# A change to a kernel

A Trainium2 kernel in raw Bass. Each change is traced through the code before it is run; then its result is given, and at the end why.

## The inputs

From the reference program:

~~~python
D_MODEL = 1024
BATCH = 1
SEQ = 256
DEPTH = 1
DEC_BATCH = 8
DEC_SEQ = 1
PAST_LEN = 2048
PAGE_SIZE = 128
D_CONV = D_MODEL
CONV_W = 3
D_SSM = D_MODEL
SSM_H = 16
SSM_GROUPS = D_SSM // SSM_H
STATE_N = 64
DT_MIN = 0.001
DT_MAX = 0.1
N_EXPERTS = 64
TOP_K = 8
N_ROUTE_GROUPS = 8
TOPK_GROUPS = 4
D_EXPERT = 256
D_SHARED = 256
ROUTED_SCALE = 2.5
LN_EPS = 1e-5
ALPHA = (2.0 * DEPTH) ** 0.25
BETA = (8.0 * DEPTH) ** -0.25
D_IN = 3 * D_CONV + D_SSM + 2 * D_MODEL
kernel_name = "hybrid_shortconv_s5_moe_decode_step"
F32 = jnp.float32
~~~

The reference program's inputs, by name, type and shape:

~~~text
x_prompt: float32 [1, 256, 1024]
x_sample: float32 [8, 1, 1024]
state_conv: float32 [1, 8, 2, 1024]
state_ssm_re: float32 [1, 8, 64, 64]
state_ssm_im: float32 [1, 8, 64, 64]
w_in: float32 [1, 1024, 6144]
b_in: float32 [1, 6144]
conv_w: float32 [1, 3, 1024]
w_conv_out: float32 [1, 1024, 1024]
a_re: float32 [1, 64, 64]
a_im: float32 [1, 64, 64]
log_dt: float32 [1, 64]
ssm_b_re: float32 [1, 64, 64, 16]
ssm_b_im: float32 [1, 64, 64, 16]
ssm_c_re: float32 [1, 64, 16, 64]
ssm_c_im: float32 [1, 64, 16, 64]
ssm_d: float32 [1, 1024]
w_glu: float32 [1, 1024, 1024]
b_glu: float32 [1, 1024]
w_ssm_out: float32 [1, 1024, 1024]
w_o: float32 [1, 1024, 1024]
ln1_g: float32 [1, 1024]
ln1_b: float32 [1, 1024]
w_router: float32 [1, 1024, 64]
router_bias: float32 [1, 64]
w_gate: float32 [1, 64, 1024, 256]
w_up: float32 [1, 64, 1024, 256]
w_down: float32 [1, 64, 256, 1024]
ws_gate: float32 [1, 1024, 256]
ws_up: float32 [1, 1024, 256]
ws_down: float32 [1, 256, 1024]
ln2_g: float32 [1, 1024]
ln2_b: float32 [1, 1024]
~~~

## The kernel

This version passes the check below. Parts that the changes do not touch are left out, as marked.

~~~python
from contextlib import ExitStack
import numpy as np
import concourse.bass as bass
from concourse import mybir
ALU = mybir.AluOpType
ACT = mybir.ActivationFunctionType
AX = mybir.AxisListType
F32 = mybir.dt.float32
I32 = mybir.dt.int32
P = 128
D = 1024
KC = D // P
LP = 256
NS = 8
T = LP + NS
G, H, N = 64, 16, 64
NT = G * N // P
PB = P // 32
# ... lines 19 to 22 left out
HC = KC // 2
E = 64
F = 256
FC = F // P
TOPK, RG, TOPG = 8, 8, 4
EG = E // RG
ROUTED_SCALE = 2.5
EPS = 1e-5
ALPHA = 2.0 ** 0.25
TC = 3
US, CG, XC, BG, GA, GB, CONV, GLU, SSM, OUT = (i * KC for i in range(10))
STRIPS = 10 * KC
RING = 4
# ... lines 36 to 39 left out
V_BIN = 0
V_BGLU = V_BIN + 6 * KC
V_CW = V_BGLU + KC
V_D = V_CW + 3 * KC
V_LN = V_D + KC
V_ARE = V_LN + 4 * KC
# ... lines 46 to 48 left out
NV = V_RB + E
# ... lines 50 to 53 left out
GONE = -1e30
class Steps:
    def __init__(self, eng, sem):
        self.eng, self.sem, self.n = eng, sem, 0
    def did(self, ins):
        ins.then_inc(self.sem, 1)
        self.n += 1
        return self.n
    def settle(self):
        self.eng.wait_ge(self.sem, self.n)
def build(nc, x_t, w_front, vecs, b_sm, c_sm, h0, conv_state, w_router, w_gu, w_dn,
          o_y, o_conv_p, o_conv_s, o_ssm_p, o_ssm_s):
    with ExitStack() as ctx:
        def sb(name, shape, dt=F32):
            return ctx.enter_context(nc.sbuf_tensor(name, shape, dt))
        def sem(name):
            return ctx.enter_context(nc.semaphore(name))
        def carve(flat, *shapes):
            at, out = 0, []
            for shape in shapes:
                n = int(np.prod(shape))
                names = "abcd"[:len(shape)]
                v = flat[:, at:at + n].rearrange(f"p ({' '.join(names)}) -> p {' '.join(names)}", **{m: k for m, k in zip(names, shape)})
                out.append(v)
                at += n
            assert at <= flat.shape[1], (at, flat.shape)
            return out
        SL = 64
        SLOTS = 4
        PAIRS = E // 2
# ... lines 84 to 89 stand in the diff
        tri = sb("tri", [P, P])
        mu = sb("mu", [P, 3, T])
        sml = sb("sml", [P, 24, NT])
        cst = sb("cst", [P, KC, 2, NS])
        rounds = sb("rounds", [P, 1], I32)
        idx = sb("idx", [P, 2], mybir.dt.uint32)
        xT = sb("xT", [P, KC, T])
# ... lines 97 to 101 left out
        low = sb("low", [P, 6 * D])
        high = sb("high", [P, 2 * NT * T + 4096 + 2 * NT * SEG + NT * ROW + 2 * NT * 32 + 2 * NT * NS])
        b_in_sm, bb, bT = carve(low[:], (2, NT, 32), (2, NT, 32), (2, KC, P))
        gab, gbb = carve(low[:], (KC, T), (KC, T))
        xt, prod, cosT, sinT, decay, cS, h0s = carve(
# ... lines 107 to 123 stand in the diff
        slot_loaded = [sem(f"slot{i}_loaded") for i in range(RING)]
        strips_done = sem("strips_done")
        bank_free = [sem(f"bank{i}_free") for i in range(2)]
        ident_ready = sem("ident_ready")
        before_ready = sem("before_ready")
        scores_cleared = sem("scores_cleared")
        pool_own = sem("pool_own")
        dve_own = sem("dve_own")
# ... lines 132 to 144 left out
        y_ready_ssm = sem("ssm_out_ready")
        y_used = sem("ssm_out_used")
        z_ready = sem("z_ready")
        v_ready = sem("v_ready")
        u_ready = sem("u_ready")
        glu_ready = sem("glu_ready")
# ... lines 151 to 163 stand in the diff
        rows_stored = sem("rows_stored")
        picks_ready = sem("picks_ready")
        counted = sem("counted")
        lists_ready = sem("lists_ready")
        iotas_ready = sem("iotas_ready")
        gathers_cleared = sem("gathers_cleared")
        shared_gu = sem("shared_gu")
        shared_silu = sem("shared_silu")
        shared_h = sem("shared_h")
        shared_dn = sem("shared_dn")
        shared_used = sem("shared_used")
        gu_in = [sem(f"gu_slot{i}_loaded") for i in range(4)]
# ... lines 176 to 179 left out
        selected = sem("selected")
# ... lines 181 to 194 left out
        combined = sem("combined")
        added = sem("added")
        y_ready = sem("y_ready")
        stored = sem("stored")
        def over_segments(table, k):
            return table[:, UNIT * k:UNIT * k + UNIT].rearrange("p (o t) s -> p o t s", o=1).broadcast_to([P, NSEG, UNIT, SEG])
# ... lines 201 to 208 left out
        with nc.Block() as block:
            def n_rounds(eng):
                eng.wait_ge(lists_ready, 1)
                return eng.value_load(rounds[0:1, 0:1], min_val=1, max_val=5)
            @block.sync
            def _(sp):
                sp.dma_start(vec[:], vecs).then_inc(s_vec, 16)
                sp.dma_start(xT[:], x_t).then_inc(s_x, 16)
# ... lines 217 to 223 left out
                parts = [("gu", E, 3), ("dn", E, 3), ("gu", 0, 0), ("gu", 1, 1), ("dn", 0, 0), ("dn", 1, 1), ("gu", 2, 2), ("dn", 2, 2)]
                for n in range(RING, STRIPS):
# ... lines 226 to 232 left out
                    if n == GLU + 2:
                        sp.wait_ge(fin_ready, 3)
                        sp.dma_start(o_ssm_p, sml[:, 18:20]).then_inc(ssm_stored, 16)
                        sp.dma_start(o_ssm_s, h0s).then_inc(ssm_stored, 16)
                        sp.wait_ge(y_ready_ssm, KC)
                        sp.dma_start(wr, w_router).then_inc(router_loaded, 16)
                    if n > GLU + 2 and n % 2 == 0 and parts:
                        kind, e, s = parts.pop(0)
                        if kind == "gu":
                            sp.dma_start(gu[:, s], w_gu[e]).then_inc(gu_in[s], 16)
                        else:
                            sp.dma_start(dn[:, s], w_dn[e]).then_inc(dn_in[s], 16)
                for c in range(TC):
                    sp.wait_ge(xrow_ready, c + 1)
                    sp.dma_start(x_dram[c * P:c * P + tok[c]], xrow[0:tok[c], c]).then_inc(rows_stored, 16)
                sp.wait_ge(shared_gu, 2 * FC)
                sp.dma_start(gu[:, 3], w_gu[3]).then_inc(gu_in[3], 16)
                sp.wait_ge(shared_dn, KC)
                sp.dma_start(dn[:, 3], w_dn[3]).then_inc(dn_in[3], 16)
                R = n_rounds(sp)
                all_gathered = sp.snap(R * (16 * PAIRS // 2) + 16)
                with sp.Fori(1, R * (PAIRS // 2)) as q:
                    for pair in range(2):
                        sp.wait_ge(gu_done, q * 2 + (pair - 1))
                        for s in (2 * pair, 2 * pair + 1):
                            e = (q * SLOTS + s) % E
                            sp.dma_start(gu[:, s], w_gu[bass.ds(e, 1)].rearrange("o p f -> (o p) f")).then_inc(gu_in[s], 16)
                        sp.wait_ge(dn_done, q * 2 + (pair - 1))
                        for s in (2 * pair, 2 * pair + 1):
                            e = (q * SLOTS + s) % E
# ... lines 263 to 274 stand in the diff
                st.did(pool.memset(ones[:], 1.0))
                st.settle()
                pool.affine_select(out=ident[:], in_=ones[:], pattern=[[-1, P]], compare_op=ALU.is_equal,
                                   fill=0.0, base=0, channel_multiplier=1).then_inc(ident_ready, 1)
                pool.affine_select(out=tri[:], in_=ones[:], pattern=[[1, P]], compare_op=ALU.is_gt,
# ... lines 280 to 282 left out
                for k in range(UNITS):
                    pool.wait_ge(demod_done, k + 1)
                    pool.tensor_tensor(prompt_part(0, k), half_prod(k, 0), half_prod(k, 1), ALU.add)
                    pool.tensor_tensor(prompt_part(1, k), half_prod(k, 2), half_prod(k, 3), ALU.subtract).then_inc(xt_made, 1)
                for k in range(UNITS):
                    pool.wait_ge(rot_done, k + 1)
                    pool.tensor_tensor(prompt_part(0, k), half_prod(k, 0), half_prod(k, 1), ALU.subtract)
                    pool.tensor_tensor(prompt_part(1, k), half_prod(k, 2), half_prod(k, 3), ALU.add).then_inc(h_made, 1)
                pool.wait_ge(h_made, UNITS)
# ... lines 292 to 297 stand in the diff
                pool.memset(x_rows, 0.0).then_inc(gathers_cleared, 1)
                for b in range(2):
                    pool.wait_ge(bank_free[b], STRIPS // 2)
                pool.iota(iota, pattern=[[1, SL]], base=0, channel_multiplier=0, allow_small_or_imprecise_dtypes=True).then_inc(iotas_ready, 1)
                pool.iota(tokid, pattern=[[P, TC]], base=1, channel_multiplier=1, allow_small_or_imprecise_dtypes=True).then_inc(iotas_ready, 1)
                pool.wait_ge(stat_out, 2)
# ... lines 304 to 310 stand in the diff
                    pool.indirect_dma_start(x_rows[:, u], None, x_dram, bass.IndirectOffsetOnAxis(ap=idx[:, u:u + 1], axis=0),
                                            bounds_check=last_x, oob_is_err=False).then_inc(gathered[u], 16)
# ... lines 313 to 318 stand in the diff
                        pool.wait_ge(idx_ready, it + 3)
                        pool.wait_ge(turned, it + 1)
                        gather(u)
            @block.scalar
            def _(act):
                act.sem_inc(y_copied, 1)
                act.wait_ge(angles_ready, 1)
                act.activation(sml[:, 8:10], sml[:, 8:10], ACT.Sin).then_inc(sines_ready, 1)
                act.wait_ge(s_vec, 16)
                def projected(n, out, func):
                    act.wait_ge(strips_done, n + 1)
                    act.activation(out[:, n % KC], psum[:, 5 + n % 2, 0:T], func,
                                   bias=vec[:, V_BIN + n:V_BIN + n + 1]).then_inc(bank_free[n % 2], 1)
                for n in range(US, TURN_AT):
                    projected(n, us, ACT.Identity)
                act.wait_ge(bt_turned, 1)
                for r in range(2):
                    act.activation(bT[:, r].rearrange("p (a c) s -> p a (c s)", a=2), psum[:, 2 * r:2 * r + 2, :], ACT.Copy).then_inc(bt_ready, 1)
                for n in range(TURN_AT, CG):
                    projected(n, us, ACT.Identity)
                for n in range(CG, XC):
                    projected(n, cgb, ACT.Identity)
                for n in range(XC, BG):
                    projected(n, xcb, ACT.Identity)
                for n in range(BG, GA):
                    projected(n, bgb, ACT.Identity)
                for n in range(GA, GB):
                    projected(n, gab, ACT.Sigmoid)
                for n in range(GB, CONV):
                    projected(n, gbb, ACT.Sigmoid)
                act.wait_ge(y_used, KC)
                act.activation(us[:], us[:], ACT.Gelu_apprx_tanh).then_inc(z_ready, 1)
                for n in range(GLU, SSM):
# ... lines 352 to 369 stand in the diff
                    act.activation(xg[:, u].rearrange("p (b k) s -> p b (k s)", b=2), psum[:, 2:4], ACT.Copy).then_inc(xg_ready, 1)
                rows_in(0, 1)
                with act.Fori(0, R * (PAIRS // 2)) as q:
                    for u in range(2):
# ... lines 374 to 376 left out
                        act.activation(sil_sl, psum[:, GU_BANK, 0:F], ACT.Silu).then_inc(silu_done, 1)
                        act.wait_ge(h_turned, it + 1)
                        act.activation(hT_sl.rearrange("p f s -> p (f s)"), psum[:, 7, 0:FC * 2 * SL], ACT.Copy).then_inc(hT_ready, 1)
                        rows_in(1 - u, it + 2)
# ... lines 381 to 388 stand in the diff
                st = Steps(dve, dve_own)
                def do(ins):
                    st.did(ins)
                    st.settle()
                V = vec
                a_re, a_im, ldt = (V[:, c:c + NT] for c in (V_ARE, V_AIM, V_LDT))
                S_ = [sml[:, i] for i in range(24)]
# ... lines 396 to 419 left out
                st.did(dve.tensor_scalar(cos_, t2, -1.0, 1.5707963267948966, ALU.mult, ALU.add))
                st.settle()
                dve.sem_inc(angles_ready, 1)
# ... lines 423 to 437 left out
                do(dve.tensor_tensor(t2, t2, t3, ALU.subtract))
                do(dve.tensor_tensor(fi, t2, t0, ALU.mult))
                def wide(v, m):
                    return v.rearrange("p (t o) -> p t o", o=1).broadcast_to([P, NT, m])
# ... lines 442 to 444 left out
                frw, fiw = wide(fr, 32), wide(fi, 32)
# ... lines 446 to 484 left out
                def turned_back(k):
# ... lines 486 to 489 left out
                    for r in range(2):
# ... lines 491 to 494 left out
                        last = dve.tensor_tensor(half_prod(k, with_sin), x_in, sn, ALU.mult)
                        if r == 1:
                            last.then_inc(demod_done, 1)
# ... lines 498 to 526 left out
                for b in range(2):
                    dve.wait_ge(bank_free[b], BG // 2)
                dve.wait_ge(s_cst, 16)
                do(dve.tensor_tensor(cgb[:], cgb[:], xcb[:], ALU.mult))
                dve.sem_inc(u_ready, 1)
# ... lines 532 to 535 left out
                st.settle()
                for n in range(KC):
                    st.did(dve.scalar_tensor_tensor(xcb[:, n, 1:LP], cgb[:, n, 0:LP - 1], cw(1, n), xcb[:, n, 1:LP], ALU.mult, ALU.add))
                    st.did(dve.scalar_tensor_tensor(xcb[:, n, LP:T], cst[:, n, 1], cw(1, n), xcb[:, n, LP:T], ALU.mult, ALU.add))
                st.settle()
                for n in range(KC):
                    st.did(dve.scalar_tensor_tensor(xcb[:, n, 2:LP], cgb[:, n, 0:LP - 2], cw(0, n), xcb[:, n, 2:LP], ALU.mult, ALU.add))
                    st.did(dve.scalar_tensor_tensor(xcb[:, n, LP:T], cst[:, n, 0], cw(0, n), xcb[:, n, LP:T], ALU.mult, ALU.add))
                st.settle()
# ... lines 545 to 553 left out
                def skip_added(c):
                    dve.wait_ge(y_ready_ssm, c + 1)
# ... lines 556 to 561 left out
                for k in range(UNITS):
                    turned_forward(k)
                    if k == 7:
                        for b in range(2):
                            dve.wait_ge(bank_free[b], GA // 2)
                        do(dve.tensor_tensor(xcb[:], xcb[:], bgb[:], ALU.mult))
                        dve.sem_inc(v_ready, 1)
# ... lines 569 to 571 left out
                for b in range(2):
                    dve.wait_ge(bank_free[b], CONV // 2)
                for n in range(CONV, GLU):
                    dve.wait_ge(strips_done, n + 1)
                    dve.tensor_tensor(bgb[:, n % KC], psum[:, 5 + n % 2, 0:T], gab[:, n % KC], ALU.mult).then_inc(bank_free[n % 2], 1)
# ... lines 577 to 580 left out
                for n in range(GLU, SSM):
                    dve.wait_ge(bank_free[n % 2], n // 2 + 1)
                    dve.tensor_tensor(cgb[:, n % KC], us[:, n % KC], xcb[:, n % KC], ALU.mult).then_inc(glu_ready, 1)
                for n in range(SSM, OUT):
                    c_ = n % KC
                    dve.wait_ge(strips_done, n + 1)
                    dve.tensor_tensor(gbb[:, c_], psum[:, 5 + n % 2, 0:T], gbb[:, c_], ALU.mult).then_inc(bank_free[n % 2], 1)
                    dve.wait_ge(bank_free[n % 2], n // 2 + 1)
                    dve.tensor_tensor(bgb[:, c_], gbb[:, c_], bgb[:, c_], ALU.add).then_inc(m_ready, 1)
                for n in range(OUT, STRIPS):
                    dve.wait_ge(strips_done, n + 1)
                    dve.scalar_tensor_tensor(xcb[:, n % KC], xT[:, n % KC], ALPHA, psum[:, 5 + n % 2, 0:T], ALU.mult, ALU.add).then_inc(bank_free[n % 2], 1)
# ... lines 593 to 673 stand in the diff
                                      iota.rearrange("p (c j s) -> p c j s", c=1, j=1).broadcast_to([P, TC, 2, SL]),
                                      p2.rearrange("p c (j s) -> p c j s", s=1).broadcast_to([P, TC, 2, SL]), ALU.is_equal).then_inc(select_ready, 1)
                    dve.wait_ge(select_ready, nth)
                    dve.tensor_scalar(p2, p2, -float(SL), None, ALU.add).then_inc(shifted, 1)
                def indices(u, base):
                    for j in range(2):
                        h = slice(SL * j, SL * j + SL)
                        dve.tensor_copy(meta[h, u], psum[h, 6, 2 * j:2 * j + 2]).then_inc(dve_idx, 1)
                    dve.wait_ge(dve_idx, base + 2)
                    dve.tensor_scalar(dest[:, u], meta[:, u, 1:2], 0.0, BIG, ALU.is_equal, ALU.mult).then_inc(dve_idx, 1)
                    dve.wait_ge(dve_idx, base + 3)
# ... lines 685 to 695 stand in the diff
                dve.wait_ge(numbers_ready, 1)
                st.did(dve.memset(sw[:, 1], 0.0))
                st.did(dve.memset(y_rows[:, 1], 0.0))
                st.settle()
                dve.wait_ge(shared_used, KC)
                dve.sem_inc(sw_ready, 1)
                dve.sem_inc(added, 1)
                def add(n, first):
                    dve.wait_ge(combined, first + (n + 2))
                    dve.tensor_tensor(acc[:, n], acc[:, n], psum[:, SUM_BANKS[n % 3], 0:T], ALU.add).then_inc(added, 1)
                with dve.Fori(0, R * (PAIRS // 2)) as q:
                    for u in range(2):
                        it = q * 2 + u
                        dve.wait_ge(idx_ready, it + 1)
                        dve.tensor_scalar(sw[:, u], token_no, meta[:, u, 1:2], meta[:, u, 0:1], ALU.is_equal, ALU.mult).then_inc(sw_ready, 1)
# ... lines 711 to 713 left out
                        dve.wait_ge(added, it * KC + 1)
# ... lines 715 to 717 left out
                        dve.tensor_tensor(h_sl, sil_sl, psum[:, GU_BANK, F:2 * F], ALU.mult).then_inc(hx_ready, 1)
# ... lines 719 to 724 left out
                last = dve.snap(R * (PAIRS * KC))
                dve.wait_ge(added, last + 1)
                for n in range(KC):
                    add(n, last)
# ... lines 729 to 736 stand in the diff
                def strip(n, rhs, rhs_ready=None, between=None):
                    pe.wait_ge(slot_loaded[n % RING], 16 * (n // RING + 1))
                    if n >= 2:
                        pe.wait_ge(bank_free[n % 2], n // 2)
                    for k in range(KC):
                        if rhs_ready is not None:
                            pe.wait_ge(rhs_ready, k + 1)
                        ins = pe.matmul(psum[:, 5 + n % 2, 0:T], ring[:, n % RING, k], rhs[:, k], start=(k == 0), stop=(k == KC - 1))
                        if k == KC - 1:
                            ins.then_inc(strips_done, 1)
                        if between is not None:
                            between(k)
                def state_inputs(k, r):
                    c = UNIT * k // PB
                    if k % 2 == 0 and r == 0:
                        pe.wait_ge(bank_free[c % 2], c // 2 + 1)
                    if k:
                        pe.wait_ge(bx_used, 2 * (k - 1) + r + 1)
                    for j in range(UNIT):
                        i = (UNIT * k + j) % PB
                        rows = slice(32 * i, 32 * i + 32)
                        ins = pe.matmul(psum[:, 2 * r + j, 0:T], bT[rows, r, c, :], us[rows, c, :], start=True, stop=True)
                    ins.then_inc(bx_ready, 1)
                def outputs(c):
# ... lines 761 to 763 left out
                    for r in range(2):
                        for i in range(PB):
                            ins = pe.matmul(psum[32 * i:32 * i + 32, Y_BANK[c % 2], 0:T], cS[:, r, PB * c + i], xt[:, r, :, PB * c + i],
                                            start=(r == 0), stop=(r == 1))
                    ins.then_inc(y_ready_ssm, 1)
                for n in range(US, CG):
                    if n == TURN_AT:
                        pe.wait_ge(ident_ready, 1)
                        pe.wait_ge(bb_ready, 1)
                        for r in range(2):
                            for c in range(KC):
                                ins = pe.transpose(psum[:, 2 * r + c // 4, (c % 4) * P:(c % 4) * P + P],
                                                   bb[:, r, PB * c:PB * c + PB].rearrange("p t c -> p (t c)"), ident[:])
                        ins.then_inc(bt_turned, 1)
                    strip(n, xT)
                pe.wait_ge(bt_ready, 2)
                for n in range(CG, XC):
# ... lines 781 to 784 left out
                    strip(n, xT, between=inputs_between)
                pe.wait_ge(negc_ready, 1)
                for n in range(XC, CONV):
                    strip(n, xT)
# ... lines 789 to 794 left out
                        outputs(Y_AFTER.index(n))
                pe.wait_ge(z_ready, 1)
                for n in range(GLU, SSM):
# ... lines 798 to 832 stand in the diff
                        ins = pe.matmul(psum[:, 6, c * E:c * E + E], tri[:] if b == c else ones[:], pk[:, b], start=(b == 0), stop=(b == min(c, TC - 1)))
                ins.then_inc(counted, 1)
                def select(u, pair):
                    for c in range(TC):
                        ins = pe.matmul(psum[:, 6, 0:4], S[:, u, c], val[:, c, bass.ds(pair * 2, 2)].rearrange("p e v -> p (e v)"), start=(c == 0), stop=(c == TC - 1))
                    ins.then_inc(selected, 1)
                def turn(u):
# ... lines 840 to 847 stand in the diff
                    select(u, u)
                pe.wait_ge(shared_h, FC)
                pe.wait_ge(dn_in[3], 16)
                for n in range(KC):
                    if n > 1:
                        pe.wait_ge(shared_used, n - 1)
# ... lines 854 to 859 stand in the diff
                pe.sem_inc(combined, 1)
                def combine(u, first):
                    for n in range(KC):
                        if n > 2:
                            pe.wait_ge(added, first + (n - 1))
                        pe.matmul(psum[:, SUM_BANKS[n % 3], 0:T], y_rows[:, u, n * P:n * P + P], sw[:, u], start=True, stop=True).then_inc(combined, 1)
                with pe.Fori(0, R * (PAIRS // 2)) as q:
                    for u in range(2):
                        it = q * 2 + u
                        pe.wait_ge(xg_ready, it + 1)
                        for j in range(2):
                            s = 2 * u + j
                            pe.wait_ge(gu_in[s], q * 16 + (32 if s == 3 else 16))
                        for k in range(KC):
                            for j in range(2):
                                ins = pe.matmul(psum[SL * j:SL * j + SL, GU_BANK, :], xg[:, u, k, SL * j:SL * j + SL], gu[:, 2 * u + j, k],
                                                start=(k == 0), stop=(k == KC - 1))
                        ins.then_inc(gu_done, 1)
                        pe.wait_ge(y_copied, it + 1)
                        pe.wait_ge(sw_ready, it + 1)
                        combine(1 - u, it * KC)
                        pe.wait_ge(hx_ready, it + 2)
                        for f in range(FC):
                            ins = pe.transpose(psum[:, 7, f * P:f * P + P], h_sl[:, f * P:f * P + P], ident[:])
                        ins.then_inc(h_turned, 1)
# ... lines 885 to 893 left out
                        pe.wait_ge(added, it * KC + (KC + 1))
                        for h in range(2):
                            for f in range(FC):
                                for j in range(2):
                                    ins = pe.matmul(psum[SL * j:SL * j + SL, 4 + h, :], hT_sl[:, f, SL * j:SL * j + SL],
                                                    dn[:, 2 * u + j, f, h * 512:h * 512 + 512], start=(f == 0), stop=(f == FC - 1))
                        ins.then_inc(dn_done, 1)
                pairs = pe.snap(R * PAIRS)
# ... lines 902 to 912 stand in the diff
           ln1_g, ln1_b, w_router, router_bias, w_gate, w_up, w_down,
           ws_gate, ws_up, ws_down, ln2_g, ln2_b):
    import concourse.bacc as bacc
# ... lines 916 to 930 left out
    bin_ = chunks(a(b_in)[0].reshape(6, D)[order])
    dt = np.repeat(a(log_dt)[0][:, None], N, axis=1)
    rb = np.repeat(a(router_bias)[0][None, :], P, axis=0)
    vecs = np.concatenate([bin_.reshape(P, -1), chunks(b_glu[0]), chunks(conv_w[0]).reshape(P, -1), chunks(ssm_d[0]),
                           chunks(ln1_g[0]), chunks(ln1_b[0]), chunks(ln2_g[0]), chunks(ln2_b[0]),
                           by_state(a_re[0]), by_state(a_im[0]), by_state(dt), rb], axis=1)
# ... lines 937 to 949 left out
    def experts_out(w, n):
        return a(w).reshape(n, FC, P, D).transpose(0, 2, 1, 3).reshape(n, P, FC * D)
    arrays = {
# ... lines 953 to 959 left out
        "w_router": a(w_router)[0].reshape(KC, P, E).transpose(1, 0, 2),
        "w_gu": np.concatenate([experts_in(w_gate[0], w_up[0], E), experts_in(ws_gate[0], ws_up[0], 1)], axis=0),
        "w_dn": np.concatenate([experts_out(w_down[0], E), experts_out(ws_down[0], 1)], axis=0),
    }
    outs = {"o_y": (P, KC, T), "o_conv_p": (P, KC, 2), "o_conv_s": (P, KC, 2, NS), "o_ssm_p": (P, 2, NT), "o_ssm_s": (P, 2, NT, NS)}
# ... lines 965 to 981 left out
~~~

## The check

Each version is built for the chip and then run in the instruction-level simulator with its race detector on. The run must end, and the outputs must be finite and agree with the reference within bounds. A version can fail by a data race, a semaphore race, a deadlock, NaN or inf, wrong values, a read of memory that it has not written, or a refusal by the build. The simulator fills memory that was never written with NaN and refuses most reads of bytes that still belong to an earlier tile. The race detector takes semaphore waits and drains, with what follows from them, as order. Queue order serves between TensorE's matmuls and transposes, except in the row-tile case below; on another engine it does not order a compute instruction's write after an earlier compute instruction's read, whatever the distance. It also counts as data races, when nothing orders them, two engines on one PSUM bank and 32-partition quadrant, reads included; two matmuls from different row tiles of one tiling mode into one bank and quadrant; and two Pool instructions in which different Q7 cores both read or both write the same 16 partitions, the cores being counted from each operand's start partition. A wait on an engine's compute instruction covers its earlier compute instructions. Most reads of SBUF or PSUM bytes last written under another tensor's name are refused, padding included.

## Change 1, to the kernel above

~~~diff
--- before.py
+++ after.py
@@ -84,6 +84,8 @@
         BIG = float(1 << 20)
         GU_BANK = 0
         SUM_BANKS = (1, 4, 5)
+        MEAN_BANK, SQUARE_BANK = (4, 7), (7, 0)
+        SHARED_BANKS = (7, 4, 2, 3)
         vec = sb("vec", [P, NV])
         ident = sb("ident", [P, P])
         ones = sb("ones", [P, P])
@@ -107,17 +109,19 @@
             high[:], (2, NSEG, NT, ROW), (2, 4, UNIT * LP), (NT, SEG), (NT, SEG), (NT, ROW), (2, NT, 32), (2, NT, NS))
         x_rows, xg, y_rows = carve(low[:], (2, D), (2, KC, P), (2, D))
         gu, dn, xrow, wr = carve(high[:], (SLOTS, KC, 2 * F), (SLOTS, FC, D), (TC, D), (KC, E))
-        hT, sil, hT_sl, h_sl, sil_sl, scores, rt, top8, cmp, before = carve(
+        hT, sil, hT_sl, h_sl, sil_sl, scores, rt, top8, cmp, before, scores_t, logits_t = carve(
             ring[:].rearrange("p s k m -> p (s k m)"), (FC, T), (FC, T), (FC, 2 * SL), (F,), (F,),
-            (TC, E), (5, TC, E), (TC, RG, 8), (TC, RG, RG), (RG, RG))
-        val, pos, S, iota, pk, small = carve(xT[:].rearrange("p k t -> p (k t)"), (TC, E, 2), (TC, E), (2, TC, 2 * SL), (SL,), (TC, E), (64,))
+            (TC, E), (5, TC, E), (TC, RG, 8), (TC, RG, RG), (RG, RG), (TC * P,), (T,))
+        val, pos, S, iota, pk, small, group = carve(xT[:].rearrange("p k t -> p (k t)"), (TC, E, 2), (TC, E), (2, TC, 2 * SL), (SL,), (TC, E), (64,), (3, TC, RG))
         token_no, sw = carve(us[:].rearrange("p k t -> p (k t)"), (T,), (2, T))
+        wr_g = y_rows[:, 1, 0:KC * E].rearrange("p (k e) -> p k e", k=KC)
         meta, dest = carve(sml[:].rearrange("p a t -> p (a t)"), (2, 2), (2, 1))
         r_, x1, sq = xcb[:], cgb[:], us[:]
         acc = xcb[:]
         tok = [P, P, NS]
         x_dram = nc.dram_tensor("x_rows_dram", [T, D], F32, kind="Internal").ap()
         tokid = small[:, 0:TC]
+        router_bias = sml[0:E, 23, 0:1]
         psum = ctx.enter_context(nc.psum_tensor("banks", [P, 8, 512], F32))
         Y_BANK = (4, 7)
         s_vec, s_x, s_b, s_c, s_h0, s_cst = (sem(n) for n in ("vec_loaded", "x_loaded", "b_loaded", "c_loaded", "h0_loaded", "cst_loaded"))
@@ -151,13 +155,21 @@
         m_ready = sem("m_ready")
         conv_stored = sem("conv_stored")
         ssm_stored = sem("ssm_stored")
-        stat_in = sem("stat_in")
+        centered = sem("centered")
+        squared = sem("squared")
         stat_out = sem("stat_out")
         var_ready = sem("var_ready")
         std_ready = sem("std_ready")
         x1_ready = sem("x1_ready")
         logits_ready = sem("logits_ready")
         scores_ready = sem("scores_ready")
+        gained = sem("router_gained")
+        bias_out = sem("router_bias_out")
+        bias_ready = sem("router_bias_ready")
+        logits_scaled = sem("logits_scaled")
+        scores_turned = sem("scores_turned")
+        x1_scaled = sem("x1_scaled")
+        y_scaled = sem("y_scaled")
         router_loaded = sem("router_loaded")
         xrow_turned = sem("xrow_turned")
         xrow_ready = sem("xrow_ready")
@@ -263,12 +275,12 @@
                             sp.dma_start(dn[:, s], w_dn[bass.ds(e, 1)].rearrange("o p f -> (o p) f")).then_inc(dn_in[s], 16)
                 for u in range(2):
                     sp.wait_ge(gathered[u], all_gathered)
-                for h in range(2):
-                    sp.wait_ge(y_ready, HC * (h + 1))
-                    sp.dma_start(o_y[:, HC * h:HC * h + HC], x1[:, HC * h:HC * h + HC]).then_inc(stored, 16)
+                for h in range(KC // 2):
+                    sp.wait_ge(y_ready, 2 * h + 2)
+                    sp.dma_start(o_y[:, 2 * h:2 * h + 2], x1[:, 2 * h:2 * h + 2]).then_inc(stored, 16)
                 sp.wait_ge(conv_stored, 16 * 3)
                 sp.wait_ge(ssm_stored, 16 * 2)
-                sp.wait_ge(stored, 16 * 2)
+                sp.wait_ge(stored, 16 * (KC // 2))
             @block.gpsimd
             def _(pool):
                 st = Steps(pool, pool_own)
@@ -292,6 +304,10 @@
                 for r in range(2):
                     pool.tensor_copy(samples(h0s[:, r]), xt[:, r, :, :, SEG:ROW]).then_inc(fin_ready, 1)
                 pool.tensor_copy(sml[:, 18:20], xt[:, :, NSEG - 1, :, SEG - 1]).then_inc(fin_ready, 1)
+                pool.wait_ge(router_loaded, 16)
+                pool.wait_ge(y_ready_ssm, KC)
+                for k in range(KC):
+                    pool.tensor_scalar(wr_g[:, k], wr[:, k], vec[:, V_LN + k:V_LN + k + 1], None, ALU.mult).then_inc(gained, 1)
                 pool.wait_ge(strips_done, STRIPS)
                 pool.affine_select(out=before, in_=ones[:, 0:RG * RG].rearrange("p (g h) -> p g h", g=RG), pattern=[[1, RG], [-1, RG]],
                                    compare_op=ALU.is_gt, fill=0.0, base=0, channel_multiplier=0).then_inc(before_ready, 1)
@@ -304,7 +320,6 @@
                 pool.iota(token_no, pattern=[[1, T]], base=1, channel_multiplier=0, allow_small_or_imprecise_dtypes=True).then_inc(numbers_ready, 1)
                 pool.wait_ge(rows_stored, 16 * TC)
                 pool.wait_ge(gathers_cleared, 1)
-                R = n_rounds(pool)
                 last_x = pool.to_reg(T - 1)
                 def gather(u):
                     pool.sem_inc(rows_moved, 1)
@@ -313,6 +328,7 @@
                 for u in range(2):
                     pool.wait_ge(idx_ready, u + 1)
                     gather(u)
+                R = n_rounds(pool)
                 with pool.Fori(0, R * (PAIRS // 2)) as q:
                     for u in range(2):
                         it = q * 2 + u
@@ -352,18 +368,28 @@
                     act.wait_ge(strips_done, n + 1)
                     act.activation(xcb[:, n % KC], psum[:, 5 + n % 2, 0:T], ACT.Sigmoid,
                                    bias=vec[:, V_BGLU + n % KC:V_BGLU + n % KC + 1]).then_inc(bank_free[n % 2], 1)
-                act.wait_ge(var_ready, 1)
-                act.activation(mu[:, 1], mu[:, 1], ACT.Sqrt).then_inc(std_ready, 1)
+                def squares(nth, src):
+                    for n in range(KC):
+                        act.wait_ge(centered, nth * KC + n + 1)
+                        act.activation(sq[:, n], src[:, n], ACT.Square).then_inc(squared, 1)
+                    act.wait_ge(var_ready, nth + 1)
+                    act.activation(mu[:, 1], mu[:, 1], ACT.Sqrt).then_inc(std_ready, 1)
+                squares(0, r_)
+                act.wait_ge(bias_out, 1)
+                act.activation(router_bias, psum[0:E, 1, 0:1], ACT.Copy).then_inc(bias_ready, 1)
                 act.wait_ge(scores_cleared, 1)
-                act.wait_ge(logits_ready, TC)
-                for c in range(TC):
-                    act.activation(scores[0:tok[c], c], psum[0:tok[c], 7, c * E:c * E + E], ACT.Sigmoid).then_inc(scores_ready, 1)
+                act.wait_ge(bias_ready, 1)
+                act.wait_ge(logits_scaled, 1)
+                act.activation(scores_t[0:E, 0:T], logits_t[0:E], ACT.Sigmoid, bias=router_bias).then_inc(scores_ready, 1)
+                for n in range(KC):
+                    act.wait_ge(x1_scaled, n + 1)
+                    act.activation(x1[:, n], x1[:, n], ACT.Identity, bias=vec[:, V_LN + KC + n:V_LN + KC + n + 1]).then_inc(x1_ready, 1)
                 for c in range(TC):
                     act.wait_ge(xrow_turned, c + 1)
                     act.activation(xrow[0:tok[c], c], psum[0:tok[c], 2 * (c % 2):2 * (c % 2) + 2].rearrange("p b f -> p (b f)"), ACT.Copy).then_inc(xrow_ready, 1)
                 act.wait_ge(shared_gu, 2 * FC)
                 for f in range(FC):
-                    act.activation(sil[:, f], psum[:, f, 0:T], ACT.Silu).then_inc(shared_silu, 1)
+                    act.activation(sil[:, f], psum[:, SHARED_BANKS[f], 0:T], ACT.Silu).then_inc(shared_silu, 1)
                 R = n_rounds(act)
                 def rows_in(u, it):
                     act.wait_ge(turned, it)
@@ -381,8 +407,10 @@
                         act.wait_ge(dn_done, it + 1)
                         act.wait_ge(combined, it * KC + 1)
                         act.activation(y_rows[:, u], psum[:, 4:6].rearrange("p b f -> p (b f)"), ACT.Copy).then_inc(y_copied, 1)
-                act.wait_ge(var_ready, 2)
-                act.activation(mu[:, 1], mu[:, 1], ACT.Sqrt).then_inc(std_ready, 1)
+                squares(1, acc)
+                for n in range(KC):
+                    act.wait_ge(y_scaled, n + 1)
+                    act.activation(x1[:, n], x1[:, n], ACT.Identity, bias=vec[:, V_LN + 3 * KC + n:V_LN + 3 * KC + n + 1]).then_inc(y_ready, 1)
             @block.vector
             def _(dve):
                 dve.sem_inc(hx_ready, 1)
@@ -593,81 +621,72 @@
                 for b in range(2):
                     dve.wait_ge(bank_free[b], STRIPS // 2)
                 def norm(nth, src):
-                    wide = mu[:, 0:1].broadcast_to([P, KC, T])
                     dve.wait_ge(stat_out, 2 * nth + 1)
-                    do(dve.tensor_scalar(mu[:, 0], psum[:, 4, 0:T], 1.0 / D, None, ALU.mult))
-                    do(dve.tensor_tensor(src, src, wide, ALU.subtract))
-                    do(dve.tensor_tensor(sq[:], src, src, ALU.mult))
-                    dve.sem_inc(stat_in, 1)
+                    for n in range(KC):
+                        dve.scalar_tensor_tensor(src[:, n], psum[:, MEAN_BANK[nth], 0:T], -1.0 / D, src[:, n], ALU.mult, ALU.add).then_inc(centered, 1)
+                    dve.wait_ge(centered, KC * (nth + 1))
                     dve.wait_ge(stat_out, 2 * nth + 2)
-                    do(dve.tensor_scalar(mu[:, 0], psum[:, 4, 0:T], 1.0 / D, EPS, ALU.mult, ALU.add))
+                    do(dve.tensor_scalar(mu[:, 0], psum[:, SQUARE_BANK[nth], 0:T], 1.0 / D, EPS, ALU.mult, ALU.add))
                     do(dve.reciprocal(mu[:, 1], mu[:, 0]))
                     dve.sem_inc(var_ready, 1)
                     dve.wait_ge(std_ready, nth + 1)
-                    do(dve.tensor_tensor(mu[:, 2], mu[:, 1], mu[:, 1], ALU.mult))
-                    do(dve.tensor_tensor(mu[:, 2], mu[:, 2], mu[:, 0], ALU.mult))
-                    do(dve.tensor_scalar(mu[:, 2], mu[:, 2], -0.5, 1.5, ALU.mult, ALU.add))
-                    do(dve.tensor_tensor(mu[:, 0], mu[:, 2], mu[:, 1], ALU.mult))
-                    do(dve.tensor_tensor(src, src, wide, ALU.mult))
+                    do(dve.scalar_tensor_tensor(mu[:, 2], mu[:, 1], -0.5, mu[:, 0], ALU.mult, ALU.mult))
+                    do(dve.tensor_tensor(mu[:, 2], mu[:, 2], mu[:, 1], ALU.mult))
+                    do(dve.scalar_tensor_tensor(mu[:, 0], mu[:, 2], 1.5, mu[:, 1], ALU.add, ALU.mult))
+                biased, masked, left, picked, wts = (rt[:, i] for i in range(5))
+                gs, rank, cnt = (group[:, i] for i in range(3))
+                total, cm, over = small[:, 30:33], small[:, 33:34], small[:, 34:38]
+                dve.memset(scores_t, 0.5).then_inc(scores_cleared, 1)
+                dve.wait_ge(iotas_ready, 2)
+                st.did(dve.memset(pk, 0.0))
+                st.did(dve.tensor_copy(val[:, :, :, 1], tokid.rearrange("p (c o) -> p c o", o=1).broadcast_to([P, TC, E])))
                 norm(0, r_)
+                dve.wait_ge(logits_ready, 1)
+                dve.tensor_tensor(logits_t[0:E], psum[0:E, 0, 0:T], mu[0:E, 0], ALU.mult).then_inc(logits_scaled, 1)
                 for n in range(KC):
-                    st.did(dve.tensor_scalar(x1[:, n], r_[:, n], vec[:, V_LN + n:V_LN + n + 1], vec[:, V_LN + KC + n:V_LN + KC + n + 1], ALU.mult, ALU.add))
-                st.settle()
-                dve.sem_inc(x1_ready, 1)
-                biased, masked, left, picked, wts = (rt[:, i] for i in range(5))
-                gs, rank, cnt = (small[:, 6 + 8 * i:6 + 8 * i + 8] for i in range(3))
-                total, cm, over = small[:, 30:33], small[:, 33:34], small[:, 34:38]
-                dve.memset(scores, 0.5).then_inc(scores_cleared, 1)
-                dve.wait_ge(iotas_ready, 2)
-                do(dve.memset(pk, 0.0))
-                dve.wait_ge(scores_ready, TC)
+                    dve.scalar_tensor_tensor(x1[:, n], r_[:, n], vec[:, V_LN + n:V_LN + n + 1], mu[:, 0], ALU.mult, ALU.mult).then_inc(x1_scaled, 1)
+                dve.wait_ge(scores_turned, 1)
+                scores_in = psum[:, 5, 0:TC * E].rearrange("p (c e) -> p c e", c=TC)
                 rb = vec[:, V_RB:V_RB + E].rearrange("p (o e) -> p o e", o=1).broadcast_to([P, TC, E])
-                do(dve.tensor_tensor(biased, scores, rb, ALU.add))
+                st.did(dve.tensor_copy(scores, scores_in))
+                do(dve.tensor_tensor(biased, scores_in, rb, ALU.add))
                 for c in range(TC):
                     for g in range(RG):
                         st.did(dve.max(top8[:, c, g], biased[:, c, g * EG:g * EG + EG]))
                 st.settle()
                 dve.wait_ge(before_ready, 2)
+                do(dve.tensor_tensor(gs, top8[:, :, :, 0], top8[:, :, :, 1], ALU.add))
+                me = gs.rearrange("p c (g o) -> p c g o", o=1).broadcast_to([P, TC, RG, RG])
+                other = gs.rearrange("p c (o g) -> p c o g", o=1).broadcast_to([P, TC, RG, RG])
+                earlier = before.rearrange("p (o g) h -> p o g h", o=1).broadcast_to([P, TC, RG, RG])
+                do(dve.tensor_tensor(cmp, other, me, ALU.is_equal))
+                do(dve.tensor_tensor(cmp, cmp, earlier, ALU.mult))
+                do(dve.tensor_reduce(cnt, cmp, AX.X, ALU.add))
+                do(dve.tensor_tensor(cmp, other, me, ALU.is_gt))
+                do(dve.tensor_reduce(rank, cmp, AX.X, ALU.add))
+                do(dve.tensor_tensor(rank, rank, cnt, ALU.add))
+                do(dve.tensor_scalar(rank, rank, float(TOPG), GONE, ALU.is_ge, ALU.mult))
+                gm = rank.rearrange("p c (g o) -> p c g o", o=1).broadcast_to([P, TC, RG, EG])
+                do(dve.tensor_tensor(masked.rearrange("p c (g e) -> p c g e", g=RG), biased.rearrange("p c (g e) -> p c g e", g=RG), gm, ALU.add))
                 for c in range(TC):
-                    do(dve.tensor_tensor(gs, top8[:, c, :, 0], top8[:, c, :, 1], ALU.add))
-                    me = gs.rearrange("p (g o) -> p g o", o=1).broadcast_to([P, RG, RG])
-                    other = gs.rearrange("p (o g) -> p o g", o=1).broadcast_to([P, RG, RG])
-                    eq = cmp[:, c]
-                    do(dve.tensor_tensor(eq, other, me, ALU.is_equal))
-                    do(dve.tensor_tensor(eq, eq, before, ALU.mult))
-                    do(dve.tensor_reduce(cnt, eq, AX.X, ALU.add))
-                    do(dve.tensor_tensor(eq, other, me, ALU.is_gt))
-                    do(dve.tensor_reduce(rank, eq, AX.X, ALU.add))
-                    do(dve.tensor_tensor(rank, rank, cnt, ALU.add))
-                    do(dve.tensor_scalar(rank, rank, float(TOPG), None, ALU.is_lt))
-                    do(dve.tensor_scalar(rank, rank, -GONE, GONE, ALU.mult, ALU.add))
-                    gm = rank.rearrange("p (g o) -> p g o", o=1).broadcast_to([P, RG, EG])
-                    do(dve.tensor_tensor(masked[:, c].rearrange("p (g e) -> p g e", g=RG), biased[:, c].rearrange("p (g e) -> p g e", g=RG), gm, ALU.add))
-                    do(dve.max(top8[:, c, 0], masked[:, c]))
-                    do(dve.match_replace(left[:, c], top8[:, c, 0], masked[:, c], 3 * GONE))
+                    st.did(dve.max(top8[:, c, 0], masked[:, c]))
+                st.settle()
+                for c in range(TC):
+                    st.did(dve.match_replace(left[:, c], top8[:, c, 0], masked[:, c], 3 * GONE))
+                st.settle()
                 do(dve.tensor_tensor(picked, left, masked, ALU.not_equal))
                 st.did(dve.tensor_copy(pk[:, 0:2], picked[:, 0:2]))
                 st.did(dve.tensor_copy(pk[0:NS, 2], picked[0:NS, 2]))
                 st.settle()
                 dve.sem_inc(picks_ready, 1)
+                st.did(dve.tensor_scalar(left, pk, -1000.0, 1000.0, ALU.mult, ALU.add))
                 do(dve.tensor_tensor(wts, scores, picked, ALU.mult))
                 do(dve.tensor_reduce(total, wts, AX.X, ALU.add))
                 do(dve.reciprocal(total, total))
-                for c in range(TC):
-                    st.did(dve.tensor_scalar(val[:, c, :, 0], wts[:, c], total[:, c:c + 1], ROUTED_SCALE, ALU.mult, ALU.mult))
-                    st.did(dve.tensor_scalar(val[:, c, :, 1], pk[:, c], 0.0, tokid[:, c:c + 1], ALU.mult, ALU.add))
-                st.settle()
-                do(dve.tensor_scalar(left, pk, -1000.0, 1000.0, ALU.mult, ALU.add))
+                do(dve.tensor_scalar(total, total, ROUTED_SCALE, None, ALU.mult))
+                do(dve.tensor_tensor(val[:, :, :, 0], wts, total.rearrange("p (c o) -> p c o", o=1).broadcast_to([P, TC, E]), ALU.mult))
                 dve.wait_ge(counted, 1)
-                st.did(dve.tensor_tensor(pos, psum[:, 6, 0:TC * E].rearrange("p (c e) -> p c e", c=TC), left, ALU.add))
-                do(dve.tensor_reduce(cm, psum[:, 6, TC * E:TC * E + E], AX.X, ALU.max))
-                for i in range(4):
-                    st.did(dve.tensor_scalar(over[:, i:i + 1], cm, float(SL * (i + 1)), None, ALU.is_gt))
-                st.settle()
-                do(dve.tensor_reduce(cm, over, AX.X, ALU.add))
-                do(dve.tensor_scalar(rounds[:], cm, 1.0, None, ALU.add))
-                dve.sem_inc(lists_ready, 1)
-                R = n_rounds(dve)
+                do(dve.tensor_tensor(pos, psum[:, 6, 0:TC * E].rearrange("p (c e) -> p c e", c=TC), left, ALU.add))
                 def select(u, pair, nth):
                     p2 = pos[:, :, bass.ds(pair * 2, 2)]
                     dve.tensor_tensor(S[:, u].rearrange("p c (j s) -> p c j s", j=2),
@@ -685,11 +704,21 @@
                     dve.scalar_tensor_tensor(idx[:, u:u + 1], meta[:, u, 1:2], -1.0, dest[:, u], ALU.add, ALU.add).then_inc(idx_ready, 1)
                 for u in range(2):
                     select(u, u, u + 1)
+                do(dve.tensor_reduce(cm, psum[:, 6, TC * E:TC * E + E], AX.X, ALU.max))
+                for i in range(4):
+                    st.did(dve.tensor_scalar(over[:, i:i + 1], cm, float(SL * (i + 1)), None, ALU.is_gt))
+                st.settle()
+                do(dve.tensor_reduce(cm, over, AX.X, ALU.add))
+                do(dve.tensor_scalar(rounds[:], cm, 1.0, None, ALU.add))
+                dve.sem_inc(lists_ready, 1)
+                for u in range(2):
                     dve.wait_ge(selected, u + 1)
                     indices(u, 3 * u)
                 for f in range(FC):
                     dve.wait_ge(shared_silu, f + 1)
-                    dve.tensor_tensor(hT[:, f], sil[:, f], psum[:, FC + f, 0:T], ALU.mult).then_inc(shared_h, 1)
+                    dve.wait_ge(shared_gu, FC + f + 1)
+                    dve.tensor_tensor(hT[:, f], sil[:, f], psum[:, SHARED_BANKS[FC + f], 0:T], ALU.mult).then_inc(shared_h, 1)
+                R = n_rounds(dve)
                 for n in range(KC):
                     dve.wait_ge(shared_dn, n + 1)
                     dve.scalar_tensor_tensor(acc[:, n], x1[:, n], ALPHA, psum[:, 4 + n % 2, 0:T], ALU.mult, ALU.add).then_inc(shared_used, 1)
@@ -729,8 +758,7 @@
                 dve.wait_ge(added, last + (KC + 1))
                 norm(1, acc)
                 for n in range(KC):
-                    dve.tensor_scalar(x1[:, n], acc[:, n], vec[:, V_LN + 2 * KC + n:V_LN + 2 * KC + n + 1],
-                                      vec[:, V_LN + 3 * KC + n:V_LN + 3 * KC + n + 1], ALU.mult, ALU.add).then_inc(y_ready, 1)
+                    dve.scalar_tensor_tensor(x1[:, n], acc[:, n], vec[:, V_LN + 2 * KC + n:V_LN + 2 * KC + n + 1], mu[:, 0], ALU.mult, ALU.mult).then_inc(y_scaled, 1)
             @block.tensor
             def _(pe):
                 pe.wait_ge(s_x, 16)
@@ -798,35 +826,52 @@
                     strip(n, us)
                 for n in range(SSM, OUT):
                     strip(n, cgb, rhs_ready=glu_ready if n == SSM else None)
+                def column_sum(k, src, bank):
+                    return pe.matmul(psum[:, bank, 0:T], ones[:], src[:, k], start=(k == 0), stop=(k == KC - 1))
+                def sum_residual(k):
+                    pe.wait_ge(bank_free[(OUT + k) % 2], (OUT + k) // 2 + 1)
+                    return column_sum(k, r_, MEAN_BANK[0])
                 for n in range(OUT, STRIPS):
                     strip(n, bgb, rhs_ready=m_ready if n == OUT else None)
-                def column_sums(src):
+                    if n > OUT:
+                        sum_residual(n - 1 - OUT)
+                sum_residual(KC - 1).then_inc(stat_out, 1)
+                def sum_squares(nth):
                     for k in range(KC):
-                        ins = pe.matmul(psum[:, 4, 0:T], ones[:], src[:, k], start=(k == 0), stop=(k == KC - 1))
+                        pe.wait_ge(squared, nth * KC + k + 1)
+                        ins = column_sum(k, sq, SQUARE_BANK[nth])
                     ins.then_inc(stat_out, 1)
-                for b in range(2):
-                    pe.wait_ge(bank_free[b], STRIPS // 2)
-                column_sums(r_)
-                pe.wait_ge(stat_in, 1)
-                column_sums(sq)
-                pe.wait_ge(x1_ready, 1)
                 pe.wait_ge(router_loaded, 16)
-                for c in range(TC):
+                for k in range(KC):
+                    ins = pe.matmul(psum[0:E, 1, 0:1], wr[:, k], vec[:, V_LN + KC + k:V_LN + KC + k + 1], start=(k == 0), stop=(k == KC - 1))
+                ins.then_inc(bias_out, 1)
+                sum_squares(0)
+                pe.wait_ge(gained, KC)
+                for k in range(KC):
+                    ins = pe.matmul(psum[0:E, 0, 0:T], wr_g[:, k], r_[:, k], start=(k == 0), stop=(k == KC - 1))
+                ins.then_inc(logits_ready, 1)
+                def turn_scores():
+                    pe.wait_ge(scores_ready, 1)
+                    for c in range(TC):
+                        ins = pe.transpose(psum[:, 5, c * E:c * E + E], scores_t[0:E, c * P:c * P + P], ident[0:E, 0:E])
+                    ins.then_inc(scores_turned, 1)
+                def shared_in(f):
                     for k in range(KC):
-                        ins = pe.matmul(psum[0:tok[c], 7, c * E:c * E + E], x1[:, k, c * P:c * P + tok[c]], wr[:, k], start=(k == 0), stop=(k == KC - 1))
-                    ins.then_inc(logits_ready, 1)
+                        if f == 0:
+                            pe.wait_ge(x1_ready, k + 1)
+                            if k == KC // 2:
+                                turn_scores()
+                        ins = pe.matmul(psum[:, SHARED_BANKS[f], 0:T], gu[:, 3, k, f * P:f * P + P], x1[:, k], start=(k == 0), stop=(k == KC - 1))
+                    ins.then_inc(shared_gu, 1)
+                pe.wait_ge(gu_in[3], 16)
+                shared_in(0)
                 for c in range(TC):
                     if c == 2:
                         pe.wait_ge(xrow_ready, 1)
                     for k in range(KC):
                         ins = pe.transpose(psum[0:tok[c], 2 * (c % 2) + k // 4, (k % 4) * P:(k % 4) * P + P], x1[:, k, c * P:c * P + tok[c]], ident[:])
                     ins.then_inc(xrow_turned, 1)
-                pe.wait_ge(xrow_ready, TC)
-                pe.wait_ge(gu_in[3], 16)
-                for f in range(2 * FC):
-                    for k in range(KC):
-                        ins = pe.matmul(psum[:, f, 0:T], gu[:, 3, k, f * P:f * P + P], x1[:, k], start=(k == 0), stop=(k == KC - 1))
-                    ins.then_inc(shared_gu, 1)
+                shared_in(1)
                 pe.wait_ge(picks_ready, 1)
                 for c in range(TC + 1):
                     for b in range(min(c + 1, TC)):
@@ -840,8 +885,9 @@
                     for k in range(KC):
                         ins = pe.transpose(psum[:, 2 + k // 4, (k % 4) * P:(k % 4) * P + P], x_rows[:, u, k * P:k * P + P], ident[:])
                     ins.then_inc(turned, 1)
-                R = n_rounds(pe)
+                pe.wait_ge(xrow_ready, TC)
                 for u in range(2):
+                    shared_in(2 + u)
                     pe.wait_ge(select_ready, u + 1)
                     if u:
                         pe.wait_ge(idx_ready, u)
@@ -854,6 +900,7 @@
                     for f in range(FC):
                         ins = pe.matmul(psum[:, 4 + n % 2, 0:T], dn[:, 3, f, n * P:n * P + P], hT[:, f], start=(f == 0), stop=(f == FC - 1))
                     ins.then_inc(shared_dn, 1)
+                R = n_rounds(pe)
                 pe.wait_ge(gathered[0], 16)
                 turn(0)
                 pe.wait_ge(shared_used, KC)
@@ -902,11 +949,18 @@
                 last = pe.snap(R * (PAIRS * KC))
                 pe.wait_ge(y_copied, pairs + 1)
                 pe.wait_ge(sw_ready, pairs + 1)
-                combine(1, last)
-                pe.wait_ge(added, last + (KC + 1))
-                column_sums(acc)
-                pe.wait_ge(stat_in, 2)
-                column_sums(sq)
+                def sum_of_layer(k):
+                    pe.wait_ge(added, last + (k + 2))
+                    return column_sum(k, acc, MEAN_BANK[1])
+                for n in range(KC):
+                    if n > 2:
+                        pe.wait_ge(added, last + (n - 1))
+                    pe.matmul(psum[:, SUM_BANKS[n % 3], 0:T], y_rows[:, 1, n * P:n * P + P], sw[:, 1], start=True, stop=True).then_inc(combined, 1)
+                    if n > 1:
+                        sum_of_layer(n - 2)
+                sum_of_layer(KC - 2)
+                sum_of_layer(KC - 1).then_inc(stat_out, 1)
+                sum_squares(1)
 def kernel(x_prompt, x_sample, state_conv, state_ssm_re, state_ssm_im,
            w_in, b_in, conv_w, w_conv_out, a_re, a_im, log_dt,
            ssm_b_re, ssm_b_im, ssm_c_re, ssm_c_im, ssm_d, w_glu, b_glu, w_ssm_out, w_o,
~~~

### Trace

1. Hunks in order.
- Constants: `MEAN_BANK` (4,7), `SQUARE_BANK` (7,0), `SHARED_BANKS` (7,4,2,3).
- Carves: `scores_t`, `logits_t` in `ring`; `group` in `xT`; `wr_g` in `low` (`y_rows[:, 1, 0:512]`); `router_bias` in `sml[0:64, 23]`.
- Semaphores: `stat_in` goes, nine new ones come.
- SP: four output DMAs.
- Pool: `wr_g = wr * gain`; `n_rounds` later.
- ACT: squares, router bias from bank 1, sigmoid into `scores_t`, bias adds on `x1`, silu from banks 7 and 4.
- DVE: new `norm`, logits from bank 0, scores from bank 5, batched routing, memsets and `val` copy earlier, rounds later, `hT` from banks 2 and 3.
- PE: sums interleaved with the OUT strips, bias and logits matmuls, score transposes, `shared_in` spread out, final combine with `sum_of_layer`.

2. Is `wr_g` clear of live data in `low`? `y_rows` starts at 2048+2048 = 4096, so `wr_g` is [5120, 5632). `gab`, `gbb` end at 2·8·264 = 4224. `b_in_sm`, `bb`, `bT` take 2048 each, so `bT` is [4096, 6144) and overlaps. `bT` is read by `state_inputs`; Pool's write follows its `demod_done` and `rot_done` waits and `pool.wait_ge(y_ready_ssm, KC)`, which covers every earlier PE matmul. DVE's later `memset(y_rows[:, 1], 0.0)` follows `dve.wait_ge(logits_ready, 1)`. Both ends are ordered. The Pool operands all start at partition 0, and the gain in `vec` is an SBUF pointer scalar.

3. Does `dve.memset(scores_t, 0.5)` overrun strips still reading `ring`? It follows `dve.wait_ge(bank_free[b], STRIPS // 2)`, and each DVE read of strip n waited `strips_done >= n+1`, so strip 79 is done. `ring` holds 4·8·128 = 4096; the carve uses 528+528+256+256+256+192+960+192+192+64+384+264 = 4072, which fits.

4. `pk`, `val` and `group` lie in `xT`, last read by DVE in the OUT loop; the same `bank_free` waits of 40 cover those reads. The carve is 384+192+768+64+192+64+72 = 1736 of 2112. `tokid` is read after `iotas_ready >= 2`. The two `st.did` are settled inside `norm`.

5. `sum_residual(k)`: k=0 waits `bank_free[0] >= 72//2+1 = 37`, the count after strip 72 is consumed; k=7 waits `bank_free[1] >= 40`. Bank 4 was last read for the SSM outputs, covered through `y_used`, `z_ready`. Strips use banks 5 and 6, so their `start` leaves bank 4's bits alone. The sum is sound.

6. Norm 0. DVE reads bank 4 after `stat_out >= 1`; ACT squares after `centered`; PE sums into bank 7 after `squared`. `sq` is `us`, read by DVE in the GLU loop, covered by `centered`. With y = `mu[:, 1]`, v = `mu[:, 0]`: (-0.5·y·v·y + 1.5)·y is the same Newton step as before. The logits matmul reads centred `r_` after `squared >= 8`, and `r_` is no longer scaled in place. Logits = rstd·(Wg·r) + W·b.

7. Bank 1: PE writes the bias, ACT reads after `bias_out`. The xrow transposes for c=0 write banks 0 and 1 after `x1_ready >= 8`, an ACT count later than the bias copy, and through `x1_scaled` later than DVE's read of bank 0. `router_bias` overlaps neither `sml[:, 18:20]` nor `meta`, `dest` at the start of `sml`.

8. `turn_scores` writes bank 5 at k=4 inside the bank 7 group, a different bank. `scores_ready` comes from ACT before its `x1` adds and does not need PE past the logits, so no cycle. Columns 264 to 383 of `scores_t` hold the memset 0.5, so all 128 partitions of bank 5 are finite. Bank 7 was read by DVE for the variance before `x1_scaled`, which `x1_ready` carries to `shared_in(0)`. `shared_in(1)` writes bank 4, whose DVE readers came earlier still.

9. Routing: rank >= 4 gives `GONE`, otherwise 0 (or -0), the same mask as the two old lines. `left` is rewritten after `picked` was settled. `cmp` has shape (TC, RG, RG), fitting the batched form.

10. Bank 6, first select. The old code reduced the counts `psum[:, 6, TC*E:TC*E+E]` before `lists_ready`, and PE's `R = n_rounds(pe)` waited on it before any `select`. Both pieces moved. New DVE order: `pos` from bank 6; `select(0,0,1)` increments `select_ready` to 1; `select(1,1,2)` to 2; then `do(dve.tensor_reduce(cm, psum[:, 6, TC * E:TC * E + E], AX.X, ALU.max))`, a read of bank 6 columns 192 to 255 on all partitions.

11. PE order for u=0: `pe.wait_ge(xrow_ready, TC)`, `shared_in(2)`, `pe.wait_ge(select_ready, 1)`, then `select(0, 0)` writes `psum[:, 6, 0:4]` on all partitions. Is this write ordered against the reduce? PE's last waits on DVE up to here are `picks_ready` and `select_ready >= 1`, both incremented before the reduce. `xrow_ready` is an ACT count that does not pass through it. So the write need not follow the read.

12. Must the read follow the write? DVE's last waits before the reduce are `counted >= 1` on PE, and `dve_own` and `select_ready` on itself; `dve.wait_ge(selected, u + 1)` now stands in a second loop, after `lists_ready`. `counted` precedes `select(0, 0)` on PE. Neither direction has an edge. The Trainium skill, PSUM — Partial Sum Buffer, states that two engines on one bank and quadrant collide even at disjoint columns, and the check counts this as a data race. It needs no particular schedule: the missing order is in the code.

13. For u=1, PE waits `idx_ready >= 1`, which DVE raises after the reduce, so only the first select is exposed. No deadlock: `selected` 1 needs `select_ready` 1 and earlier counts such as `picks_ready` and `xrow_ready`, none of them raised after the reduce.

14. Shared expert. ACT waits `shared_gu >= 4`, then reads banks 7 and 4. DVE reads banks 2 and 3 after `shared_gu`; `shared_in(2)` wrote bank 2 after `xrow_ready >= 3`. The down matmuls into bank 4 follow `shared_h >= 2`, hence `shared_silu >= 2`. `turn(0)` comes after that same wait; its own waits are left out.

15. Tail. `add(n, last)` raises `added` to last+n+2, which is what `sum_of_layer(k)` waits for. Bank 7's last reader, the `hT_sl` copy, precedes `y_copied >= pairs+1` on ACT. Bank 0's readers precede the final adds on DVE and `squared` on ACT. `y_ready` runs 1 to 8, the DMAs wait 2, 4, 6, 8, and `stored` ends at 64. These close.

16. Weighing: the values, space and waits trace clean apart from steps 10 to 12. The unordered PE write and DVE read on bank 6 is present on every schedule and no earlier fault was found, so the forecast is a data race, a PSUM bank conflict.

Verdict before the run: it fails with a data race (chance of passing: 5 in 100).

### Result

The version failed with a data race.

~~~text
PsumBankConflict: PSUM bank conflict (core 0): DVE READ(banks) and the earlier PE WRITE(banks) both use PSUM bank 6, partitions 0-31, and nothing orders them: the earlier instruction is PE instruction #879 and engine DVE is only synchronized with PE instructions through #868.
Prior Instruction I-2996 :  PE Matmult out=[dt.float32@banks_set+3072:[[4096, 128], [1, 4]]] in=[dt.float32@xT_set+256:[[2112, 128], [1, 4]], dt.float32@xT_set+832:[[2112, 128], [1, 128]]] start_tensor_calc=False stop_tensor_calc=True tile_size=(128, 128) tile_position=(0, 0)  update:S[selected]++1
Current Instruction I-1556 : DVE TensorReduce out=[dt.float32@xT_set+1633:[[2112, 128], [1, 1]]] in=[dt.float32@banks_set+3264:[[4096, 128], [1, 64]]] op=AluOpType.max axis=AxisListType.X  update:S[dve_own]++1
~~~

## Trying a fix

Steps 10 to 12 found this: #879, at `banks_set+3072` (6·512), updates `selected`, so it is `select(0, 0)`; `TensorReduce` I-1556 reads +3264, column 192, into `cm` (1600 + 33 = 1633). The reduce can be moved ahead of `select_ready` 1; `lists_ready` can stay later.

~~~diff
--- before.py
+++ after.py
@@ -688,4 +688,5 @@
                 dve.wait_ge(counted, 1)
                 do(dve.tensor_tensor(pos, psum[:, 6, 0:TC * E].rearrange("p (c e) -> p c e", c=TC), left, ALU.add))
+                do(dve.tensor_reduce(cm, psum[:, 6, TC * E:TC * E + E], AX.X, ALU.max))
                 def select(u, pair, nth):
                     p2 = pos[:, :, bass.ds(pair * 2, 2)]
@@ -705,5 +706,4 @@
                 for u in range(2):
                     select(u, u, u + 1)
-                do(dve.tensor_reduce(cm, psum[:, 6, TC * E:TC * E + E], AX.X, ALU.max))
                 for i in range(4):
                     st.did(dve.tensor_scalar(over[:, i:i + 1], cm, float(SL * (i + 1)), None, ALU.is_gt))
~~~

Both count reads of bank 6 now precede the first `select_ready` increment, for which PE waits before `select(0, 0)`. `cm` at `small[:, 33:34]` is untouched by the selects, and `dve_own` is counted by `Steps` in program order, so no number changes. `counted` already covers the read, so no cycle arises. What remains is a fault hidden later, around the left-out lines of `turn`, the loop or the tail; the printed waits there close. Chance of passing: 88 in 100.

The patched version passed the check.

The run confirms that the moved reduce clears the bank 6 fault and that no other fault shows; the patched version was not run on a chip. The patch cures it and gives up one overlap: the reduce now stands before both selects. The forecast's "the left-out lines of `turn`" is false: `turn(u)` is printed whole. No other place needs mending.

## Why change 1 failed

The deciding rule is in the Trainium skill, PSUM — Partial Sum Buffer: two engines on one bank and quadrant need an order, even at disjoint columns. Before the change the reduce preceded `lists_ready`, which PE awaited in `n_rounds(pe)` before selecting. By the same page, an overlap on a chip raises `PSUM_COLLISION` and the reader can get wrong data, here the maximum that sets `rounds` (not run).

The trace in hindsight. The forecast was right, and steps 10 to 12 decided it. One clause of step 14 is false: the waits of `turn` are not left out. `turn(u)` is printed whole and contains no wait; the call `turn(0)` follows the printed `pe.wait_ge(shared_h, FC)`, which covers DVE's reads of banks 2 and 3, and `pe.wait_ge(gathered[0], 16)`. Step 13's limit to u = 0 holds. The patched version differs from the failing one only in the place of the reduce, so the closures of steps 2 to 9, 14 and 15 hold for the check. Step 2 relied on left-out lines for the PE order of `state_inputs` before the last `outputs`, and step 5 for `y_used`, which the pass settles for the simulator alone.

To carry over. When a PSUM read or write is moved past a semaphore increment, or a helper containing a wait such as `n_rounds` is moved later, list every access to that bank and quadrant by the other engines and find the waits that order each pair, directly or through another engine; disjoint columns of one bank and quadrant give no protection.
